# A change to a kernel

A Trainium2 kernel in raw Bass. Each change is traced through the code before it is run; then its result is given, and at the end why.

## The inputs

From the reference program:

~~~python
D_MODEL = 1024
BATCH = 1
SEQ = 1024
DEPTH = 1
DEC_BATCH = 8
DEC_SEQ = 1
PAST_LEN = 4096
PAGE_SIZE = 128
N_META = 16
SSD_HEADS = 8
SSD_HEAD_DIM = 64
SSD_WIDTH = SSD_HEADS * SSD_HEAD_DIM
SSD_GROUPS = 2
D_STATE = 64
CONV_W = 4
CONV_DIM = SSD_WIDTH + 2 * SSD_GROUPS * D_STATE
SSD_CHUNK = 128
MLA_HEADS = 8
QK_NOPE = 64
QK_ROPE = 32
QK_DIM = QK_NOPE + QK_ROPE
V_DIM = 64
MLA_WIDTH = MLA_HEADS * V_DIM
Q_LORA = 384
KV_LORA = 256
ROPE_THETA = 10000.0
Q_BLOCK = 128
ATTN_SCALE = QK_DIM ** -0.5
D_FF = -(-8 * D_MODEL // (3 * 256)) * 256
EPS = 1e-6
IN_COLS = SSD_WIDTH + CONV_DIM + SSD_HEADS + Q_LORA + KV_LORA + QK_ROPE
IN_SPLITS = (SSD_WIDTH, SSD_WIDTH + CONV_DIM, SSD_WIDTH + CONV_DIM + SSD_HEADS,
             SSD_WIDTH + CONV_DIM + SSD_HEADS + Q_LORA, IN_COLS - QK_ROPE)
kernel_name = 'hybrid_ssd_mla_meta_decoder_step'
~~~

The reference program's inputs, by name, type and shape:

~~~text
x_prompt: float32 [1, 1024, 1024]
x_sample: float32 [8, 1, 1024]
cache_kv_latent: float32 [1, 320, 128, 256]
cache_k_rope: float32 [1, 320, 128, 32]
state_conv: float32 [1, 8, 3, 768]
state_ssm: float32 [1, 8, 8, 64, 64]
page_table: int32 [8, 32]
meta_tokens: float32 [16, 1024]
attn_norm_g: float32 [1, 1024]
w_in: float32 [1, 1024, 1960]
conv_w: float32 [1, 4, 768]
conv_b: float32 [1, 768]
dt_bias: float32 [1, 8]
a_log: float32 [1, 8]
d_skip: float32 [1, 8]
ssd_norm_g: float32 [1, 512]
q_norm_g: float32 [1, 384]
w_uq: float32 [1, 384, 768]
kv_norm_g: float32 [1, 256]
w_ukv: float32 [1, 256, 1024]
q_head_g_nope: float32 [1, 64]
q_head_g_rope: float32 [1, 16]
k_head_g_nope: float32 [1, 64]
k_head_g_rope: float32 [1, 16]
mla_out_g: float32 [1, 512]
w_out: float32 [1, 1024, 1024]
ffn_norm_g: float32 [1, 1024]
w_gate: float32 [1, 1024, 2816]
w_up: float32 [1, 1024, 2816]
w_down: float32 [1, 2816, 1024]
~~~

## The kernel

This version passes the check below. Parts that the changes do not touch are left out, as marked.

~~~python
import math
from contextlib import ExitStack
import concourse.bass as bass
from concourse import mybir
F32 = mybir.dt.float32
F32R = mybir.dt.float32r
I32 = mybir.dt.int32
ALU = mybir.AluOpType
ACT = mybir.ActivationFunctionType
AXX = mybir.AxisListType.X
RMAX = bass.bass_isa.ReduceOp.max
ds = bass.ds
# ... lines 13 to 45 left out
class Steps:
    def __init__(self, sem, name):
        self.sem, self.name, self.base, self.n, self.loop = sem, name, 0, 0, None
# ... lines 49 to 70 left out
def tiles_block(nc, a, s):
    ctx = ExitStack()
    sb = lambda name, shape: ctx.enter_context(nc.sbuf_tensor("t_" + name, shape, F32))
    sems = []
    def sem(name):
        sems.append(nc.alloc_semaphore("t_" + name))
        return sems[-1]
    ps = ctx.enter_context(nc.psum_tensor("t_ps", [P, 8, 512], F32))
# ... lines 79 to 90 left out
    ident = sb("ident", [P, P])
# ... lines 92 to 161 left out
    sconv_ready sconv_copied rawn_ready rawn_copied rawl_ready rawl_copied stout_ready stout_copied""".split()
# ... lines 163 to 165 left out
    stored = {n: sem("stored_" + n) for n in "ys lat kr qT kT v odd".split()}
# ... lines 167 to 180 left out
    block = ctx.enter_context(nc.Block())
# ... lines 182 to 284 left out
    def _(pool):
# ... lines 286 to 292 left out
        pool_steps(pool, pool.memset(ident[:, :], 0.0))
        pool_steps(pool, pool.affine_select(out=ident[:, :], in_=ident[:, :], compare_op=ALU.not_equal, fill=1.0,
# ... lines 295 to 511 left out
    def _(dve):
# ... lines 513 to 534 left out
        def convolve(t, p):
# ... lines 536 to 542 left out
            for kk in range(4):
                for j in range(CT):
                    parts = [(0, C, raw[p][:, j, kk:kk + C])]
                    if odd:
                        own = raw[p][:, j, 3 + META:3 + ODD] if kk == 3 else sT[:, j, 0:CW0].rearrange("p (b k) -> p b k", k=3)[:, :, kk]
                        parts.append((META, ODD, own))
# ... lines 549 to 661 left out
    def _(pe):
# ... lines 663 to 667 left out
        def turn(dst, srcs, name):
            for d, src in zip(dst, srcs):
                ins = pe.transpose(d, src, ident[0:src.shape[0], 0:src.shape[0]])
# ... lines 671 to 804 left out
    nc.clear_and_free_semaphores(sems)
# ... lines 806 to 808 left out
class Regions:
    def __init__(self, nc, ctx):
        arena = lambda name, size: Arena(nc, ctx, name, size)
        self.n_hi = arena("n_hi", KD * (SEQ + NS))
        self.n_lo = arena("n_lo", H * T)
        self.w_hi = arena("w_hi", KM * D)
        self.w_lo = arena("w_lo", H * T)
        self.rows = arena("rows", 2 * KD * P)
        sb = lambda name, shape: ctx.enter_context(nc.sbuf_tensor("r_" + name, shape, F32))
        self.mix_g, self.ffn_g, self.mhalf, self.eps = sb("mix_g", [P, KM]), sb("ffn_g", [P, KD]), sb("mhalf", [P, 2]), sb("eps", [P, 2])
        self.ident = self.w_lo.views(KM * D)("ident", [P, P])
class Arena:
    def __init__(self, nc, ctx, name, size):
        self.nc, self.size = nc, size
        ctx.enter_context(nc.sbuf_tensor("r_" + name, [P, size], F32))
        self.base = nc.sbuf_base - 4 * size
# ... lines 825 to 831 left out
class OutWeights:
    def __init__(self, nc, ctx, regions):
        sem = lambda name: ctx.enter_context(nc.semaphore("w_" + name))
        self.raw = regions.w_lo.views()("w_raw", [P, KM, D])
        self.hi, self.lo = regions.w_hi.views()("w_hi", [P, KM, D], F32R), regions.w_lo.views()("w_lo", [P, KM, D], F32R)
        rows = regions.rows.views()
        self.ys = [rows(f"m_ys{i}", [P, SW]) for i in range(2)]
        self.at = [rows(f"m_at{i}", [P, H * VD]) for i in range(2)]
        self.lo_by_pool, self.lo_by_dve = (0, 1, 2, 4, 6), (3, 5, 7)
        self.loaded, self.hi_done, self.gains_loaded = sem("loaded"), sem("hi_done"), sem("gains_loaded")
        self.lo_done = [sem(f"lo_done{i}") for i in range(2)]
        self.rows_loaded = [sem(f"rows_loaded{i}") for i in range(2)]
    def load_rows(self, sp, s, i, t):
        R, row, att_row = (NS, T, SEQ) if t == 0 else (P, (t - 1) * P + META, (t - 1) * P)
        sp.dma_start(self.ys[i % 2][0:R, :], s["ys"][row:row + R, :]).then_inc(self.rows_loaded[i % 2], 16)
        sp.dma_start(self.at[i % 2][0:R, :], s["att"][att_row:att_row + R, :]).then_inc(self.rows_loaded[i % 2], 16)
    def high(self, act, k):
        act.activation(self.hi[:, k, :], self.raw[:, k, :], ACT.Copy).then_inc(self.hi_done, 1)
    def low(self, eng, k):
        eng.wait_ge(self.hi_done, k + 1)
        eng.tensor_tensor(out=self.lo[:, k, :], in0=self.raw[:, k, :], in1=self.hi[:, k, :].bitcast(F32),
                          op=ALU.subtract).then_inc(self.lo_done[k in self.lo_by_dve], 1)
    def wait_low(self, pe, k):
        own = self.lo_by_dve if k in self.lo_by_dve else self.lo_by_pool
        pe.wait_ge(self.lo_done[k in self.lo_by_dve], own.index(k) + 1)
class Pages:
    def __init__(self, nc, ctx, a, s, regions):
        sb = lambda name, shape, dt=F32: ctx.enter_context(nc.sbuf_tensor("p_" + name, shape, dt))
        sem = lambda name: ctx.enter_context(nc.semaphore("p_" + name))
        self.a, self.s = a, s
        self.ids = sb("ids", [1, NS * NPG], I32)
        self.latn = [region.views()(f"p_latn{i}", [P, NPG, KL]) for i, region in enumerate((regions.w_hi, regions.n_hi))]
        self.krn = [sb(f"krn{i}", [P, NPG, ROPE]) for i in range(2)]
        self.wk = sb("wk", [P, 2, H * NOPE])
        self.qn = sb("qn", [NOPE, H, NS])
        self.qr = sb("qr", [P, H, NS])
        self.ids_loaded, self.w_loaded = sem("ids_loaded"), sem("w_loaded")
        self.lat_loaded = [[sem(f"lat_loaded{i}{g}") for g in range(NG)] for i in range(2)]
    def load_ids_and_weights(self, sp):
        sp.dma_start(self.ids[:, :], self.a["page_table"].rearrange("b n -> (b n)").unsqueeze(0)).then_inc(self.ids_loaded, 16)
        ukv = self.a["w_ukv"][0].rearrange("(c p) (h x) -> p c h x", p=P, x=NOPE + VD)
        for c in range(2):
            sp.dma_start(by_head(self.wk[:, c, :], NOPE), ukv[:, c, :, 0:NOPE]).then_inc(self.w_loaded, 16)
        sp.dma_start(self.qn[:, :, :], self.s["qT"][:, 0:NOPE, T:TOK].rearrange("h d b -> d h b")).then_inc(self.w_loaded, 16)
        for j in range(GP):
            sp.dma_start(self.qr[j * ROPE:(j + 1) * ROPE, :, :],
                         self.s["qT"][:, NOPE:QK, T:TOK].rearrange("h d b -> d h b")).then_inc(self.w_loaded, 16)
        sp.wait_ge(self.ids_loaded, 16)
    def load(self, sp, b, p):
        for pg in range(NPG):
            with sp.register(f"page{b}_{pg}") as reg:
                sp.reg_load(reg, self.ids[0:1, ds(b * NPG + pg, 1)])
                page = sp.snap(reg, min_val=0, max_val=self.a["cache_kv_latent"].shape[1] - 1)
                for dst, src in ((self.latn, "cache_kv_latent"), (self.krn, "cache_k_rope")):
                    sp.dma_start(dst[p][:, pg, :],
                                 self.a[src][0, ds(page, 1), :, :].rearrange("o t d -> (o t) d")).then_inc(
                                     self.lat_loaded[p][pg // GP], 16)
# ... lines 889 to 895 stand in the diff
    for t in range(NT):
        nh = {0: 8, 1: 4, 2: 2, 3: 2}.get(t, 1)
        units += [(t, list(range(h, h + nh))) for h in range(0, H, nh)]
    for u, at in enumerate((39, 43)):
        units.insert(at, (NT, list(range(u * HT, (u + 1) * HT))))
    K = len(units)
    first_unit = [min(n for n in range(K) if units[n][0] == t) for t in range(NT)]
    last_unit = [max(n for n in range(K) if units[n][0] == t) for t in range(NT)]
    tails = [n for n in range(K) if units[n][0] == NT]
    assert all(n % 2 == 1 for n in tails)
    jobs = []
    for t in range(NT):
        own = [n for n in range(K) if units[n][0] == t]
        step = 1 if len(units[own[0]][1]) > 1 else 2
        jobs += [own[i:i + step] for i in range(0, len(own), step)]
    ending = {job[-1]: j for j, job in enumerate(jobs)}
    BACK = 5
    done_order = sorted([(job[-1] + BACK, job[-1]) for job in jobs] + [(n + 3, n) for n in tails])
    ps = ctx.enter_context(nc.psum_tensor("a_ps", [P, 8, 512], F32))
    flat = ps[:, :, :].rearrange("p b c -> p (b c)")
    q, k = regions.n_lo.views()("a_q", [QK, H, T]), regions.w_lo.views()("a_k", [QK, H, T])
    v = sb("v", [P, NT + 1, H * VD])
    prob = [sb(f"prob{i}", [P, T]) for i in range(2)]
    pt = [[sb(f"pt{i}{j}", [P, 4, P]) for j in range(3)] for i in range(2)]
    at_rows = regions.rows.views()
    oT = [at_rows(f"a_oT{i}", [P, H // 2, P]) for i in range(4)]
    ptl = sb("ptl", [META, P])
    mx = [sb(f"mx{i}", [P, H]) for i in range(4)]
    nmx = [sb(f"nmx{i}", [P, H]) for i in range(4)]
    lsum = [sb(f"lsum{t}", [P, H]) for t in range(NT)]
    ltail = sb("ltail", [P, H // HT])
    att = sb("att", [P, NT, H * VD])
    atail = sb("atail", [P, H // HT, VD])
    mask = sb("mask", [P, P])
    tmask = sb("tmask", [P, META])
    ident = sb("ident", [P, P])
    loaded = [sem(f"loaded{t}") for t in range(5)]
    load_of = [0, 1, 2, 3, 3] + [4] * (NT - 4)
    loads = [3 * 16 * load_of.count(i) for i in range(5)]
    consts, scores_ready, max_ready, exp_done = [
        sem(n) for n in ("consts", "scores_ready", "max_ready", "exp_done")]
    turned = [sem("turned_for_dve"), sem("turned_for_act")]
    copied = [sem("copied_by_dve"), sem("copied_by_act")]
    o_ready, att_done, att_stored = sem("o_ready"), sem("att_done"), sem("att_stored")
    oT_copied, back_ready = sem("oT_copied"), sem("back_ready")
    dve_steps = Steps(sem("dve_steps"), "attention dve")
    pool_steps = Steps(consts, "attention constants")
    block = ctx.enter_context(nc.Block())
    O_BANK, BACK_BANK = 2, 5
    def heads_of(j):
        return [h for n in jobs[j] for h in units[n][1]]
# ... lines 947 to 969 left out
    def _(sp):
# ... lines 971 to 976 left out
        pages.load_ids_and_weights(sp)
        pages.load(sp, 0, 0)
        pages.load(sp, 1, 1)
# ... lines 980 to 991 left out
    def _(pool):
        pool_steps(pool, pool.memset(ident[:, :], 0.0))
        pool_steps(pool, pool.affine_select(out=ident[:, :], in_=ident[:, :], compare_op=ALU.not_equal, fill=1.0,
# ... lines 995 to 1093 left out
    def _(pe):
# ... lines 1095 to 1120 left out
        def turn(n):
            pe.wait_ge(exp_done, n + 1)
            for g in range(2):
# ... lines 1124 to 1130 left out
                for c, lo in enumerate(cols):
                    ins = pe.transpose(ps[:, 6 + g, c * P:(c + 1) * P], prob[n % 2][:, lo:lo + P], ident[:, :])
                ins.then_inc(turned[g], 1)
        def values(j):
# ... lines 1135 to 1139 left out
            for w in range(len(heads_of(j)) // 2):
                pair = heads_of(j)[2 * w:2 * w + 2]
                blocks = {h: [] for h in pair}
                for n in jobs[j]:
                    for g in range(2):
                        for c, (i, h, b) in enumerate(blocks_of(n)[g]):
                            if h in pair:
                                blocks[h].append((n, g, c))
                t = units[jobs[j][0]][0]
                for b in range(t + 1):
                    for i, h in enumerate(pair):
                        n, g, c = blocks[h][b]
                        pe.wait_ge(copied[g], first_turns(n) if g == 0 else n + 1)
                        for lo in range(0, VD, QT):
                            ins = pe.matmul(ps[i * VD + lo:i * VD + lo + QT, O_BANK, w * P:(w + 1) * P],
                                            v[:, b, h * VD + lo:h * VD + lo + QT], pt[g][pt_slot(n)][:, c, :],
                                            start=(b == 0), stop=(b == t))
            ins.then_inc(o_ready, 1)
        def back(j):
            pe.wait_ge(oT_copied, j + 1)
            if j >= 1:
                pe.wait_ge(att_done, outputs(jobs[j - 1][-1]))
            for w in range(len(heads_of(j)) // 2):
                ins = pe.transpose(ps[:, BACK_BANK, w * P:(w + 1) * P], oT[j % 4][:, w, :], ident[:, :])
            ins.then_inc(back_ready, 1)
        def tail_values(n):
            u = tails.index(n)
            pe.wait_ge(oT_copied, sum(job[-1] < n for job in jobs))
            def weigh(b, w, src):
                for i in range(HT):
                    h = u * HT + i
                    ins = pe.matmul(ps[i * QT:(i + 1) * QT, O_BANK, 0:VD], src[0:w, i * QT:(i + 1) * QT],
                                    v[0:w, b, h * VD:(h + 1) * VD], start=(b == 0), stop=(b == NT))
                return ins
            pe.wait_ge(copied[0], first_turns(n))
            pe.transpose(ps[0:META, 6, 0:P], prob[n % 2][:, SEQ:T], ident[:, :]).then_inc(turned[0], 1)
            for b in range(4):
                weigh(b, P, pt[0][2][:, b, :])
            pe.wait_ge(copied[1], n + 1)
            for b in range(4):
                weigh(4 + b, P, pt[1][2][:, b, :])
            pe.wait_ge(copied[0], first_turns(n) + 1)
            weigh(NT, META, ptl).then_inc(o_ready, 1)
        pe.wait_ge(consts, 2)
        for n in range(K + BACK):
            if 2 <= n < K + 2:
                turn(n - 2)
            if n - BACK in ending:
                back(ending[n - BACK])
            if n < K:
                scores(n)
            if n - 2 in ending:
                values(ending[n - 2])
# ... lines 1193 to 1198 stand in the diff
        tail = regions.n_lo.views()
        self.HP = HP = 32
        self.a, self.s, self.ps, self.latn, self.ident = a, s, ps, pages.latn, regions.ident
        self.prob = tail("s_b_prob", [P, NPG, HP])
        self.ssq = [tail(f"s_b_ssq{i}", [P, NPG, H]) for i in range(2)]
        self.sraw = [tail(f"s_b_sraw{i}", [P, NPG, H]) for i in range(2)]
        self.rs, self.krs = tail("s_b_rs", [P, NPG, H]), tail("s_b_krs", [P, NPG])
        self.scs = [tail(f"s_b_scs{i}", [P, P]) for i in range(2)]
        self.mxp, self.mx8, self.mxd = tail("s_b_mxp", [P, H]), tail("s_b_mx8", [H, 1]), tail("s_b_mxd", [H, H])
        self.lp, self.ol, self.oLT = tail("s_b_lp", [P, H]), tail("s_b_ol", [P, KL]), tail("s_b_oLT", [P, 2, H, NS])
        self.m_all, self.l_all = tail("s_b_m_all", [1, NS * H]), tail("s_b_l_all", [1, NS * H])
        self.ones8, self.ones, self.sel = tail("s_b_ones8", [H, P]), tail("s_b_ones", [P, 1]), tail("s_b_sel", [P, H])
        self.wv = tail("s_b_wv", [P, 2, H * VD])
        self.q1, self.k1 = tail("s_b_q1", [NS, H, QK]), tail("s_b_k1", [NS, H, QK])
        self.gq, self.gk = tail("s_b_gq", [NS, QK]), tail("s_b_gk", [NS, QK])
        self.v1, self.oup = tail("s_b_v1", [NS, H * VD]), tail("s_b_oup", [NS, H * VD])
        self.mg = tail("s_b_mg", [NS, 10, H])
        self.yn, self.zn = tail("s_b_yn", [NS, SW]), tail("s_b_zn", [NS, SW])
        self.new_loaded, self.ml_moved, self.stored = sem("new_loaded"), sem("ml_moved"), sem("stored")
        names = """consts wk_hi_done wk_lo_done h_done l_done sum_done ln_done wkT_ready wkT_copied qabs_ready qabs_copied qrope_copied qab_ready t_ready tc_ready
    tc_copied k_ready sq_done red_done sc_ready sc_copied scT_ready sraw_done krsq_done krs_done ssq_done rs_ready
    f2_done mxT_ready mxd_ready mxa_ready f3_done prob_ready lp_ready o_ready ol_copied oT_ready oT_copied up_ready
    merge_in merge_exp att_done
    dec_done xd_done u_done h1_done hc_done sy_done y_gated y_squared y_rstd y_normed m_saved""".split()
        self.S = {n: sem(n) for n in names}
        self.pool_steps, self.dve_steps = Steps(sem("pool_steps"), "samples pool"), Steps(sem("dve_steps"), "samples dve")
    def out(self, ins, name):
        ins.then_inc(self.S[name], 1)
    def group_of(self, b, g):
        return b * NG + g
    M_, L_, SNEW, MT, A_, E_, LT, RL, AR, ER = range(10)
    N_NEW = 2 + 3 + 6
    def load_new(self, sp):
        a, s = self.a, self.s
        ukv = a["w_ukv"][0].rearrange("(c p) (h x) -> p c h x", p=P, x=NOPE + VD)
        for c in range(2):
            sp.dma_start(self.wv[:, c, :].rearrange("p (h x) -> p h x", x=VD), ukv[:, c, :, NOPE:]).then_inc(self.new_loaded, 16)
        sp.dma_start(self.q1[:, :, :], s["s_q"]).then_inc(self.new_loaded, 16)
        sp.dma_start(self.k1[:, :, :], s["s_k"]).then_inc(self.new_loaded, 16)
        sp.dma_start(self.v1[:, :], s["v"][T:TOK, :]).then_inc(self.new_loaded, 16)
        for dst, n in ((self.gq, "q"), (self.gk, "k")):
            sp.dma_start(dst[:, 0:NOPE], a[n + "_head_g_nope"].to_broadcast([NS, NOPE])).then_inc(self.new_loaded, 16)
            for j in range(2):
                sp.dma_start(dst[:, NOPE + j * HALF:NOPE + (j + 1) * HALF],
                              a[n + "_head_g_rope"].to_broadcast([NS, HALF])).then_inc(self.new_loaded, 16)
    def move_sums(self, sp):
        sp.wait_ge(self.S["m_saved"], NS)
        sp.wait_ge(self.S["ol_copied"], NS)
        for row, src in ((self.M_, self.m_all), (self.L_, self.l_all)):
            sp.dma_start(self.mg[:, row, :], src[0:1, :].rearrange("o (b h) -> o b h", b=NS)).then_inc(self.ml_moved, 16)
    def store(self, sp):
        sp.wait_ge(self.S["att_done"], 1)
        sp.dma_start(self.s["att"][SEQ:SEQ + NS, :], self.oup[:, :]).then_inc(self.stored, 16)
    def rstd(self, act, b, p):
        act.wait_ge(self.S["ssq_done"], b + 1)
        self.out(act.activation(self.rs[:, :, :], self.ssq[p][:, :, :], ACT.Ln), "ln_done")
        act.wait_ge(self.S["ln_done"], b + 1)
        self.out(act.activation(self.rs[:, :, :], self.rs[:, :, :], ACT.Exp, scale=-0.5), "rs_ready")
    def exponents(self, act, b, p):
        act.wait_ge(self.S["f3_done"], b + 1)
        act.wait_ge(self.S["o_ready"], b + 1)
        self.out(act.activation(self.prob[:, :, 0:H], self.sraw[p][:, :, :], ACT.Exp, scale=SCALE), "prob_ready")
    def save_ol(self, act, b):
        act.wait_ge(self.S["o_ready"], b + 2)
        act.wait_ge(self.S["oT_ready"], b + 1)
        act.activation(self.ol[:, :], self.ps[:, 7, 0:KL], ACT.Copy)
        self.out(act.activation(self.l_all[:, b * H:(b + 1) * H], self.ps[0:1, 7, KL:KL + H], ACT.Copy), "ol_copied")
    def merge_exponents(self, act):
        act.wait_ge(self.S["merge_in"], 1)
        pair = self.mg[:, self.A_:self.E_ + 1, :]
        self.out(act.activation(pair, pair, ACT.Exp, scale=SCALE), "merge_exp")
    def keep_scores(self, dve, b, p, g):
        dve.wait_ge(self.S["scT_ready"], self.group_of(b, g) + 1)
        self.out(dve.tensor_copy(self.sraw[p][:, GP * g:GP * (g + 1), :],
                                 self.ps[:, 6, 0:P].rearrange("p (j h) -> p j h", h=self.HP)[:, :, 0:H]), "sraw_done")
    def finish(self, dve, b, p, step):
        S, ps, ssq, sraw, rs, steps = self.S, self.ps, self.ssq[p], self.sraw[p], self.rs, self.dve_steps
# ... lines 1276 to 1288 left out
        if step == 2:
            dve.wait_ge(S["mxT_ready"], b + 1)
            steps(dve, dve.tensor_reduce(self.mx8[:, :], ps[0:H, 7, 0:P], AXX, ALU.max))
            self.out(dve.tensor_scalar(self.mxd[:, :], self.ident[0:H, 0:H], self.mx8[:, 0:1], None, ALU.mult), "mxd_ready")
# ... lines 1293 to 1331 left out
    def scores_back(self, pe, b, g):
# ... lines 1333 to 1336 left out
        self.out(pe.transpose(self.ps[:, 6, 0:P], self.scs[g % 2][:, :], self.ident[:, :]), "scT_ready")
    def max_turned(self, pe, b):
        pe.wait_ge(self.S["f2_done"], b + 1)
        pe.wait_ge(self.S["oT_copied"], b + 1)
        self.out(pe.transpose(self.ps[0:H, 7, 0:P], self.mxp[:, :], self.ident[:, :]), "mxT_ready")
    def max_spread(self, pe, b):
        pe.wait_ge(self.S["mxd_ready"], b + 1)
        self.out(pe.matmul(self.ps[:, 7, P:P + H], self.ones8[:, :], self.mxd[:, :], start=True, stop=True), "mxa_ready")
    def weigh(self, pe, b, p):
        pe.wait_ge(self.S["lp_ready"], b + 1)
        pe.wait_ge(self.S["oT_copied"], b + 1)
        for pg in range(NPG):
            j = pg % 4
            pe.matmul(self.ps[self.HP * j:self.HP * (j + 1), 7, 0:KL], self.prob[:, pg, :], self.latn[p][:, pg, :],
                      start=(pg < 4), stop=(pg >= NPG - 4))
        self.out(pe.matmul(self.ps[0:1, 7, KL:KL + H], self.ones[:, :], self.lp[:, :], start=True, stop=True), "o_ready")
    def gather_output(self, pe, b):
        pe.wait_ge(self.S["ol_copied"], b + 1)
        for c in range(2):
            ins = pe.matmul(self.ps[:, 7, c * H:(c + 1) * H], self.ol[:, c * P:(c + 1) * P], self.sel[:, :], start=True, stop=True)
        self.out(ins, "oT_ready")
    def up(self, pe):
        pe.wait_ge(self.new_loaded, 16 * self.N_NEW)
        pe.wait_ge(self.S["oT_copied"], NS + 1)
        for h in range(H):
            for c in range(2):
                ins = pe.matmul(self.ps[0:NS, 7, h * VD:(h + 1) * VD], self.oLT[:, c, h, :], self.wv[:, c, h * VD:(h + 1) * VD],
                                start=(c == 0), stop=(c == 1))
        self.out(ins, "up_ready")
def samples_block(nc, a, s, pages, regions, weights, d):
    ctx = ExitStack()
    sb = lambda name, shape, dt=F32: ctx.enter_context(nc.sbuf_tensor("s_b_" + name, shape, dt))
    sem = lambda name: ctx.enter_context(nc.semaphore("s_" + name))
    HP = d.HP
    BH = NS * SH
    ps = d.ps
    latn, krn, lat_loaded, w_loaded, ids_loaded = pages.latn, pages.krn, pages.lat_loaded, pages.w_loaded, pages.ids_loaded
    wk, qn, qr = pages.wk, pages.qn, pages.qr
    latT = [sb(f"latT{i}", [P, 2, GP, P]) for i in range(2)]
    krT = [sb(f"krT{i}", [GP * ROPE, P]) for i in range(2)]
    latT_hi = [sb(f"latT_hi{i}", [P, 2, GP, P], F32R) for i in range(2)]
    latT_lo = [sb(f"latT_lo{i}", [P, 2, GP, P], F32R) for i in range(2)]
    wk_hi = sb("wk_hi", [P, 2, H * NOPE], F32R)
    wk_lo = sb("wk_lo", [P, 2, H * NOPE], F32R)
    wkT = regions.rows.views()("s_b_wkT", [NOPE, H, 2, P])
    qabs = sb("qabs", [P, 2 + GP, NS, HP])
    qab = [sb(f"qab{i}", [P, 2 + GP, HP]) for i in range(2)]
    ksq = [sb(f"ksq{i}", [P, H * NOPE]) for i in range(2)]
    krsq = sb("krsq", [P, NPG, ROPE])
    krs = sb("krs", [P, NPG])
    ssq, rs, sraw, prob, scs = d.ssq, d.rs, d.sraw, d.prob, d.scs
    ident, mhalf, eps = regions.ident, regions.mhalf, regions.eps
    at_state = regions.w_lo.views()
    h0, u0 = at_state("s_b_h0", [BH, SP_, SN]), at_state("s_b_u0", [BH, SP_, SN])
    xb, Bs, Cs = sb("xb", [BH, SP_]), sb("Bs", [BH, SN]), sb("Cs", [BH, SN])
    xd = sb("xd", [BH, SP_])
    sy = sb("sy", [BH, SP_])
    dt1, dta, dec, dsk = sb("dt1", [BH, 1]), sb("dta", [BH, 1]), sb("dec", [BH, 1]), sb("dsk", [BH, 1])
    yn, zn, yj = d.yn, d.zn, sb("yj", [NS, SW])
    ysm = sb("ysm", [NS, 4])
    ssd_loaded, y_stored, y_loaded = [sem(n) for n in "ssd_loaded y_stored y_loaded".split()]
    S, pool_steps, dve_steps = d.S, d.pool_steps, d.dve_steps
    N_W, N_SSD = 3 + GP, 1 + 1 + 8 + 2 + 8 + 1
    block = ctx.enter_context(nc.Block())
    out = d.out
    def after(eng, name, n):
        if not (isinstance(n, int) and n <= 0):
            eng.wait_ge(S[name], n)
    @block.sync
    def _(sp):
        ukv = a["w_ukv"][0].rearrange("(c p) (h x) -> p c h x", p=P, x=NOPE + VD)
        sp.dma_start(h0[:, :, :], a["state_ssm"][0].rearrange("b h p n -> (b h) p n")).then_inc(ssd_loaded, 16)
        sp.dma_start(xb[:, :], s["s_x"].rearrange("b (h p) -> (b h) p", p=SP_)).then_inc(ssd_loaded, 16)
        for r in range(4):
            for dst, lo in ((Bs, 0), (Cs, P)):
                sp.dma_start(dst[r:BH:4, :], s["s_bc"][:, lo:lo + P].rearrange("b (g n) -> b g n", n=SN)).then_inc(ssd_loaded, 16)
        sp.dma_start(dt1[:, :], s["s_dt"].rearrange("b h -> (b h)").unsqueeze(1)).then_inc(ssd_loaded, 16)
        sp.dma_start(dta[:, :], s["s_dta"].rearrange("b h -> (b h)").unsqueeze(1)).then_inc(ssd_loaded, 16)
        for b in range(NS):
            sp.dma_start(dsk[b * SH:(b + 1) * SH, :], a["d_skip"].rearrange("o h -> h o")).then_inc(ssd_loaded, 16)
        sp.dma_start(zn[:, :], s["s_z"]).then_inc(ssd_loaded, 16)
        d.load_new(sp)
        for m in range(1, NS // 2):
            for p in range(2):
                b = m * 2 + p
                sp.wait_ge(S["o_ready"], b)
                sp.wait_ge(ids_loaded, 16)
                pages.load(sp, b, p)
                if b == 2:
                    sp.wait_ge(S["sy_done"], 1)
                    sp.wait_ge(y_stored, 16)
                    for k in range(KM):
                        sp.dma_start(weights.raw[:, k, :], a["w_out"][0, k * P:(k + 1) * P, :]).then_inc(weights.loaded, 16)
                if b == 3:
                    sp.wait_ge(S["qabs_copied"], 1)
                    for i in range(2):
                        weights.load_rows(sp, s, i, i + 1)
                    for k in range(KM):
                        src = a["ssd_norm_g"] if k < KM // 2 else a["mla_out_g"]
                        c = k % (KM // 2) * P
                        sp.dma_start(regions.mix_g[:, k:k + 1], src[0, c:c + P].unsqueeze(1)).then_inc(weights.gains_loaded, 16)
                    sp.dma_start(regions.ffn_g[:, :], a["ffn_norm_g"][0].rearrange("(k p) -> p k", p=P)).then_inc(weights.gains_loaded, 16)
        sp.wait_ge(S["y_normed"], 1)
        sp.dma_start(s["ys"][T:TOK, :], yn[:, :]).then_inc(d.stored, 16)
        sp.wait_ge(d.stored, 16)
    def following(b, g):
        return (b, g + 1) if g + 1 < NG else (b + 1, 0)
    @block.scalar
    def _(act):
        act.wait_ge(w_loaded, 16 * N_W)
        out(act.activation(wk_hi[:, :, :], wk[:, :, :], ACT.Copy), "wk_hi_done")
        for j in range(4):
            act.wait_ge(S["wkT_ready"], j + 1)
            out(act.activation(wkT[:, 2 * j:2 * j + 2, :, :].rearrange("p h c l -> p (h c l)"), ps[0:NOPE, j, :], ACT.Copy), "wkT_copied")
        act.wait_ge(S["consts"], 1)
# ... lines 1452 to 1489 left out
        for g in range(NG):
            slot(0, 0, g, True, False)
            if g == 1:
                act.wait_ge(ssd_loaded, 16 * N_SSD)
# ... lines 1494 to 1508 left out
    def _(pool):
        pool_steps(pool, pool.memset(ident[:, :], 0.0))
        pool.affine_select(out=ident[:, :], in_=ident[:, :], compare_op=ALU.not_equal, fill=1.0,
# ... lines 1512 to 1546 left out
        for g in range(NG):
            slot(0, 0, g, True, False)
            if g == 1:
                pool.wait_ge(ssd_loaded, 16 * N_SSD)
# ... lines 1551 to 1561 left out
        pool.dma_start(a["ssm_sample"][0].rearrange("b h p n -> (b h) p n"), h0[:, :, :]).then_inc(y_stored, 16)
# ... lines 1563 to 1567 left out
        pool.wait_ge(y_stored, 16)
        pool.dma_start(s["s_y"].rearrange("b (h p) -> (b h) p", p=SP_), sy[:, :]).then_inc(y_stored, 16)
        for g in range(NG):
            slot(NS - 1, 1, g, g + 1 < NG, True)
            if g == 0:
                pool.wait_ge(y_stored, 32)
                pool.dma_start(yn[:, :], s["s_y"]).then_inc(y_loaded, 16)
# ... lines 1575 to 1579 left out
    def _(dve):
# ... lines 1581 to 1643 left out
        for g in range(NG):
# ... lines 1645 to 1647 left out
            if g == 2:
                dve.wait_ge(y_loaded, 16)
# ... lines 1650 to 1658 left out
    def _(pe):
        pe.wait_ge(S["consts"], 1)
        pe.wait_ge(w_loaded, 16 * N_W)
        for j in range(4):
            for n in range(4):
                h, c = 2 * j + n // 2, n % 2
                ins = pe.transpose(ps[0:NOPE, j, n * P:(n + 1) * P], wk[:, c, h * NOPE:(h + 1) * NOPE], ident[:, :])
# ... lines 1666 to 1672 left out
        def turn(b, p, g):
            gg = d.group_of(b, g)
            pe.wait_ge(lat_loaded[p][g], (b - p + 2) * (GP * 16))
            page = lambda j, lo, hi: latn[p][:, GP * g + j, lo:hi]
            for bank in range(2):
                after(pe, "l_done", 2 * gg + bank - 1)
                for c in range(2):
                    for j in range(2):
                        at = (c * 2 + j) * P
                        ins = pe.transpose(ps[:, bank, at:at + P], page(2 * bank + j, c * P, (c + 1) * P), ident[:, :])
                out(ins, "t_ready")
            after(pe, "tc_copied", gg)
            out(pe.transpose(ps[:, 2, 0:P], krn[p][:, GP * g:GP * (g + 1), :].rearrange("p j d -> p (j d)"), ident[:, :]), "tc_ready")
# ... lines 1686 to 1738 left out
class UpWeights:
    def __init__(self, nc, ctx, regions):
        sem = lambda name: ctx.enter_context(nc.semaphore("u_" + name))
        self.halves = Arena(nc, ctx, "halves", 4 * KM * P)
        at_first, at_second = self.halves.views(), regions.w_hi.views()
        self.raw = regions.rows.views()("gu_raw", [P, 2, KD, P])
        self.hi, self.lo = [], []
        for i, view in enumerate((at_first, at_second)):
            self.hi.append(view(f"f_gu_hi{i}", [P, 2, KD, P], F32R))
            self.lo.append(view(f"f_gu_lo{i}", [P, 2, KD, P], F32R))
        self.loaded, self.hi_done, self.lo_done = sem("loaded"), sem("hi_done"), sem("lo_done")
# ... lines 1750 to 1758 left out
def mixing_block(nc, a, s, h, nT_hi, nT_lo, up, regions, weights, d):
    ctx = ExitStack()
    sb = lambda name, shape, dt=F32: ctx.enter_context(nc.sbuf_tensor("m_" + name, shape, dt))
    sem = lambda name: ctx.enter_context(nc.semaphore("m_" + name))
    ps = d.ps
    AW = H * VD
    LAST = NT
    mix_g, ffn_g, mhalf, eps, ident = regions.mix_g, regions.ffn_g, regions.mhalf, regions.eps, regions.ident
# ... lines 1767 to 1778 left out
    o_ready h_done h_squared h_rstd n_ready nTa_ready nTb_ready nTa_copied nTb_copied""".split()
    S = {x: sem(x) for x in names}
    pool_steps, dve_steps = Steps(sem("pool_steps"), "mixing pool"), Steps(sem("dve_steps"), "mixing dve")
    block = ctx.enter_context(nc.Block())
# ... lines 1783 to 1955 left out
    def _(pe):
        def turn_ssd(i):
# ... lines 1958 to 1960 left out
            for k in range(4):
                ins = pe.transpose(ps[:, 0, k * P:k * P + R], ys[i % 2][0:R, k * P:(k + 1) * P], ident[0:R, 0:R])
            out(ins, "ysT_ready")
        def turn_att(i):
# ... lines 1965 to 1967 left out
            for k in range(4):
                ins = pe.transpose(ps[:, 1, k * P:k * P + R], at[i % 2][0:R, k * P:(k + 1) * P], ident[0:R, 0:R])
            out(ins, "atT_ready")
        def turn_norms(i):
            R = rows(i)
            pe.wait_ge(S["n_ready"], i + 1)
            for j, name in enumerate(("nTa", "nTb")):
                after(pe, name + "_copied", i)
                for k in range(4):
                    ins = pe.transpose(ps[:, 6 + j, k * P:k * P + R], n[i % 2][0:R, (4 * j + k) * P:(4 * j + k + 1) * P],
                                       ident[0:R, 0:R])
# ... lines 1979 to 2020 left out
def ffn_block(nc, a, ps, h, nT_hi, nT_lo, up, regions):
    ctx = ExitStack()
    sb = lambda name, shape, dt=F32: ctx.enter_context(nc.sbuf_tensor("f_" + name, shape, dt))
    sem = lambda name: ctx.enter_context(nc.semaphore("f_" + name))
# ... lines 2025 to 2031 left out
    down_parts, hid_parts = regions.w_hi.views(4 * KD * P), regions.w_lo.views()
# ... lines 2033 to 2039 left out
    at_last = regions.w_lo.views(3 * 2 * COLS)
# ... lines 2041 to 2045 left out
    wd_loaded, y_stored = sem("wd_loaded"), sem("y_stored")
    names = """s_by_dve s_squared s_rstd s_turned wd_hi_done wd_lo_done gate_ready up_ready exp_done v_ready hid_hi_done hid_lo_done
    down_ready h_added consts hid_s_done sample_ready sample_done""".split()
    S = {x: sem(x) for x in names}
    dve_steps, pool_steps = Steps(sem("dve_steps"), "ffn dve"), Steps(sem("pool_steps"), "ffn pool")
    block = ctx.enter_context(nc.Block())
# ... lines 2052 to 2065 left out
    def _(sp):
# ... lines 2067 to 2083 left out
        for t in range(TILES):
            if t == 0:
                sp.wait_ge(S["sample_done"], 1)
                sp.dma_start(a["y_sample"][:, 0, :], h[0:NS, 0, :]).then_inc(y_stored, 16)
            else:
                sp.wait_ge(S["h_added"], (PARTS - 1) * TILES + t + 3)
                sp.dma_start(a["y_prompt"][0, (t - 1) * P:t * P, :], h[:, t, :]).then_inc(y_stored, 16)
        sp.wait_ge(y_stored, 16 * TILES)
    @block.gpsimd
    def _(pool):
# ... lines 2094 to 2114 left out
        pool_steps(pool, pool.tensor_tensor(out=st_s[:, 0:1], in0=st_s[:, 0:1], in1=regions.eps[0:NS, 0:1], op=ALU.add))
        out(pool.tensor_tensor(out=st_s[:, 1:2], in0=st_s[:, 0:1], in1=regions.mhalf[0:NS, 0:1], op=ALU.pow), "s_rstd")
# ... lines 2117 to 2161 left out
    def _(dve):
# ... lines 2163 to 2200 left out
        out(dve.tensor_tensor(out=nv_s[:, :, :], in0=ps[:, 6, 0:KD * NS].rearrange("p (k r) -> p k r", k=KD),
                              in1=bc(regions.ffn_g[:, :], NS, 2), op=ALU.mult), "s_by_dve")
# ... lines 2203 to 2209 left out
    def _(pe):
        def hidden(f, fi):
            for c in range(NC):
# ... lines 2213 to 2216 left out
                if known(f) and f == 0 and c == 1:
                    pe.wait_ge(S["s_by_dve"], 2)
                    for k in range(KD):
                        ins = pe.transpose(ps[:, 6, k * NS:(k + 1) * NS], n_s[:, k * P:(k + 1) * P], regions.ident[0:NS, 0:NS])
# ... lines 2221 to 2226 left out
                    for k in range(KD):
                        for w, x in ((gu_hi, nT_hi), (gu_hi, nT_lo), (gu_lo, nT_hi)):
                            ins = pe.matmul(ps[:, bank + j, 0:W], w[fi][:, j, k, :], x[:, k, cols],
                                            start=(k == 0 and w is gu_hi and x is nT_hi), stop=(k == KD - 1 and w is gu_lo))
                    out(ins, name)
        def down(i, q):
            pe.wait_ge(wd_loaded, (i + 1) * 16)
            pe.wait_ge(S["hid_s_done"], (i + 1) * 2)
            pe.wait_ge(S["h_added"], i * TILES + 1)
            pe.wait_ge(S["consts"], 1)
            for j in range(4):
                fi, c = j // 2, j % 2
                ins = pe.matmul(ps[CG * j:CG * (j + 1), 4 + 2 * (q % 2), :], hid_s[q][:, fi, :],
                                wd_raw[:, fi, c * 512:(c + 1) * 512], start=True, stop=True)
            out(ins, "down_ready")
            pe.wait_ge(S["wd_lo_done"], i + 1)
            pe.wait_ge(S["hid_lo_done"], (i + 1) * 2 * NC)
            for t in range(1, TILES):
                R, col = P, (t - 1) * P
                bank = 4 + 2 * ((q + t) % 2)
                pe.wait_ge(S["h_added"], i * TILES + t + 1)
                if known(i) and i == PARTS - 1 and t == 2:
                    for c in range(2):
                        ins = pe.matmul(ps[0:NS, c, :], sum_s[:, c, :], acc_s[:, :], start=True, stop=True)
                    out(ins, "sample_ready")
                for c in range(2):
                    cols = slice(c * 512, (c + 1) * 512)
                    for fi in range(2):
                        for x, w in ((hid_hi, wd_hi), (hid_hi, wd_lo), (hid_lo, wd_hi)):
                            ins = pe.matmul(ps[0:R, bank + c, :], x[q][:, fi, col:col + R], w[:, fi, cols],
                                            start=(fi == 0 and w is wd_hi and x is hid_hi), stop=(fi == 1 and x is hid_lo))
                out(ins, "down_ready")
        def part(i, q):
            hidden(i * 2, 0)
            if not (known(i) and i == 0):
                down(i - 1, 1 - q)
            hidden(i * 2 + 1, 1)
        parts_in_loop(pe, part, PARTS)
        down(PARTS - 1, 0)
    ctx.close()
def program(nc, a):
    d = lambda name, shape: nc.dram_tensor(name, shape, F32, kind="Internal").ap()
    s = {
        "ys": d("s_ys", (TOK, SW)), "v": d("s_v", (TOK, SW)), "qT": d("s_qT", (H, QK, TOK)), "kT": d("s_kT", (H, QK, TOK)),
        "s_z": d("s_z", (NS, SW)), "s_x": d("s_x", (NS, SW)), "s_bc": d("s_bc", (NS, 2 * P)),
        "att": d("s_att", (SEQ + NS, H * VD)), "s_dt": d("s_dt", (NS, SH)), "s_dta": d("s_dta", (NS, SH)), "s_y": d("s_y", (NS, SW)), "s_q": d("s_q", (NS, H, QK)), "s_k": d("s_k", (NS, H, QK)),
    }
    with nc.allow_non_contiguous_dma(reason="small vectors into columns"):
        tiles_block(nc, a, s)
        with ExitStack() as kept, ExitStack() as both:
            regions = Regions(nc, kept)
            weights = OutWeights(nc, kept, regions)
            with ExitStack() as early:
                pages = Pages(nc, early, a, s, regions)
                attention_block(nc, s, pages, regions)
                ps = kept.enter_context(nc.psum_tensor("sm_ps", [P, 8, 512], F32))
                d = Decode(nc, both, a, s, ps, pages, regions)
                samples_block(nc, a, s, pages, regions, weights, d)
            up = UpWeights(nc, kept, regions)
            h = kept.enter_context(nc.sbuf_tensor("h", [P, NT + 1, D], F32))
            nT_hi, nT_lo = (region.views()(name, [P, KD, SEQ + NS], F32R)
                            for name, region in (("nT_hi", regions.n_hi), ("nT_lo", regions.n_lo)))
            mixing_block(nc, a, s, h, nT_hi, nT_lo, up, regions, weights, d)
            both.close()
            ffn_block(nc, a, ps, h, nT_hi, nT_lo, up, regions)
    return s
_OUTS = [
    ("y_prompt", (1, SEQ, D)), ("y_sample", (NS, 1, D)), ("kv_latent_prompt", (1, 1, T, KL)),
    ("k_rope_prompt", (1, 1, T, ROPE)), ("conv_prompt", (1, 1, 3, CONV)), ("ssm_prompt", (1, 1, SH, SP_, SN)),
    ("kv_latent_sample", (1, NS, 1, KL)), ("k_rope_sample", (1, NS, 1, ROPE)), ("conv_sample", (1, NS, 3, CONV)),
    ("ssm_sample", (1, NS, SH, SP_, SN)),
]
def rope_table(np):
    pos = np.zeros((P, NT + 1), np.float32)
    pos[0:META, 0] = np.arange(META)
    pos[META:ODD, 0] = NPG * PAGE
    pos[:, 1:] = META + np.arange(SEQ).reshape(NT, P).T
    inv = np.float32(10000.0) ** (-np.arange(HALF, dtype=np.float32) * np.float32(2.0 / ROPE))
    ang = (pos[:, :, None] * inv.astype(np.float32)).astype(np.float64)
    return np.concatenate([np.cos(ang), np.sin(ang)], axis=-1).astype(np.float32)
def kernel(**inputs):
    import numpy as np
    import concourse.bacc as bacc
    from concourse.bass_utils import run_bass_kernel_spmd
    nc = bacc.Bacc("TRN2", target_bir_lowering=False, num_devices=1)
    arrays = {"in_" + n: np.ascontiguousarray(v) for n, v in inputs.items()}
    arrays["in_rope_table"] = rope_table(np)
    a = {}
    for n, v in arrays.items():
        a[n[3:]] = nc.dram_tensor(n, v.shape, mybir.dt.from_np(v.dtype), kind="ExternalInput").ap()
    for n, shape in _OUTS:
        a[n] = nc.dram_tensor("out_" + n, shape, F32, kind="ExternalOutput").ap()
    program(nc, a)
    r = run_bass_kernel_spmd(nc, [arrays], core_ids=[0])
    return tuple(r.results[0]["out_" + n] for n, _ in _OUTS)
~~~

## The check

Each version is built for the chip and then run in the instruction-level simulator with its race detector on. The run must end, and the outputs must be finite and agree with the reference within bounds. A version can fail by a data race, a semaphore race, a deadlock, NaN or inf, wrong values, a read of memory that it has not written, or a refusal by the build. The simulator fills memory that was never written with NaN and refuses most reads of bytes that still belong to an earlier tile. The race detector takes semaphore waits and drains, with what follows from them, as order. Queue order serves between TensorE's matmuls and transposes, except in the row-tile case below; on another engine it does not order a compute instruction's write after an earlier compute instruction's read, whatever the distance. It also counts as data races, when nothing orders them, two engines on one PSUM bank and 32-partition quadrant, reads included; two matmuls from different row tiles of one tiling mode into one bank and quadrant; and two Pool instructions in which different Q7 cores both read or both write the same 16 partitions, the cores being counted from each operand's start partition. A wait on an engine's compute instruction covers its earlier compute instructions. Most reads of SBUF or PSUM bytes last written under another tensor's name are refused, padding included.

## Change 1, to the kernel above

~~~diff
--- before.py
+++ after.py
@@ -889,7 +889,10 @@
 def attention_block(nc, s, pages, regions):
     ctx = ExitStack()
     sb = lambda name, shape, dt=F32: ctx.enter_context(nc.sbuf_tensor("a_" + name, shape, dt))
-    sem = lambda name: ctx.enter_context(nc.semaphore("a_" + name))
+    sems = []
+    def sem(name):
+        sems.append(nc.alloc_semaphore("a_" + name))
+        return sems[-1]
     HT = 4
     QT = 32
     units = []
@@ -1193,6 +1196,7 @@
             if n - 2 in tails:
                 tail_values(n - 2)
     ctx.close()
+    nc.clear_and_free_semaphores(sems)
 class Decode:
     def __init__(self, nc, ctx, a, s, ps, pages, regions):
         sem = lambda name: ctx.enter_context(nc.semaphore("s_" + name))
~~~

### Trace

1. Inventory.
   - Hunk 1, in `attention_block`: `sem` stops entering `nc.semaphore("a_" + name)` into `ctx`. It calls `nc.alloc_semaphore("a_" + name)` and appends the handle to a new list `sems`.
   - Hunk 2: after `ctx.close()`, `nc.clear_and_free_semaphores(sems)` is added.
   - No buffer, PSUM bank, shape, index, wait or increment changes.

2. Semaphores covered by the list. The printed calls create `loaded0..4` (5), `consts`, `scores_ready`, `max_ready`, `exp_done` (4), `turned` (2), `copied` (2), `o_ready`, `att_done`, `att_stored` (3), `oT_copied`, `back_ready` (2) and `dve_steps` (1). That makes 19. `pool_steps` reuses `consts` and adds none. Each call runs once, so `sems` holds 19 distinct handles. Could one be cleared twice? `Steps(consts, ...)` does not call `sem`, so no.

3. Is the handle usable where the old one was? The old form gave the value of `enter_context`. The new one gives the value of `nc.alloc_semaphore`. `tiles_block` prints the same helper, and its handles go into `stored = {n: sem("stored_" + n) ...}`, so the type serves. The name `sems` is not rebound in any printed line of `attention_block`; lines 947 to 1093 are only partly visible.

4. Number live at once. Before, 19 were held until `ctx.close()`; after, 19 are held until the next statement. Nothing is allocated between the two, and `Decode` is constructed only after `attention_block` returns. The peak stays the same.

5. Order at the close. `block = ctx.enter_context(nc.Block())` is entered after every printed tensor and semaphore. `ctx.close()` therefore leaves the block first and releases the tensors next. The clear is emitted after that, outside the block. No wait of the attention block on `exp_done`, `copied` or the rest is emitted behind the clear. How strongly block exit joins the engines is something the Trainium skill does not say.

6. Could a DMA still increment a cleared semaphore? The users would be `loaded` and `att_stored`. `loads = [3 * 16 * load_of.count(i) ...]` gives full counts of 48, 48, 48, 96 and 240 (NT = 8, so `load_of` has four 4s plus the initial entries). Correction: `load_of = [0, 1, 2, 3, 3] + [4] * 4` has nine entries, so the counts are 48, 48, 48, 96 and 192. These are totals that match complete waits. The waits themselves are in left-out lines.

7. `att_stored`: does anything require its completion inside the block? At b == 3, `samples_block` runs `weights.load_rows(sp, s, i, i + 1)`, which reads `s["att"]` rows 0 to 255 with no wait on an attention semaphore. Since `att_stored` is local, the stores behind those rows have to be complete by the end of the attention block in the passing kernel. For later rows the same local semaphore is the only printed completion signal. The line of the wait is among 971 to 991, unseen and unchanged.

8. Page loads known to cross the block end are `pages.load(sp, 0, 0)` and `pages.load(sp, 1, 1)`. They increment `lat_loaded`, made in `Pages` by `ctx.enter_context(nc.semaphore("p_" + name))` on `early`. These 8 are not in `sems`. `ids_loaded` and `w_loaded` (later waited for as `16 * N_W`) are not in it either, and they keep their values for `samples_block`. A clear limited to the list leaves them alone.

9. Reuse after the free. `Decode` may receive the freed numbers, for example for `wk_hi_done`, and SP soon increments `ssd_loaded` in `samples_block`. Would an increment beat the clear? The same sequence stands at `tiles_block` followed by `Regions`, `Pages` and `attention_block`: a clear of the list, then fresh semaphores with early SP DMA increments. Lines 806 to 808, just behind that clear, are left out, so a barrier there cannot be excluded. Inside the helper, the ordering is not printed. This remains a possible semaphore race, not an established one.

10. Data order between attention and samples, such as `regions.w_lo` going from `a_k` to `s_b_h0`, came from block exit and still does. No printed line of the diff removes a wait or the `Block`.

11. Weighing. Wrong values from stale counts would require the clear to be missing, and it is present. Deadlock would require clearing a live semaphore, and the list excludes those of `Pages` and `OutWeights`. The riskiest point is a freed number incremented by `samples_block` near the clear. It leans on `nc.clear_and_free_semaphores(sems)` standing behind the exit of the block. The forecast is a pass, with a semaphore race as the main alternative.

Verdict before the run: it passes the check (chance of passing: 73 in 100).

### Result

The version failed with a semaphore race.

~~~text
SemaphoreRace: Activation (I-8585) increments semaphore 129:s_wk_hi_done from 0 to 1 but is not ordered after Pool (I-5978), which cleared it: on hardware the increment may land before that and be discarded.
~~~

## Trying a fix

Step 9 found it: semaphore 129, freed by the new last line and reissued as s_wk_hi_done, is incremented by Activation I-8585 with no order after Pool's clear I-5978. Every engine must be held behind the clear, so a barrier there covers all 19 numbers.

~~~diff
--- before.py
+++ after.py
@@ -1198,4 +1198,5 @@
     ctx.close()
     nc.clear_and_free_semaphores(sems)
+    nc.all_engine_barrier()
 class Decode:
     def __init__(self, nc, ctx, a, s, ps, pages, regions):
~~~

The barrier makes each engine wait until Pool has passed the clear, so Activation's first increment of s_wk_hi_done and every other reuse of the 19 numbers come after it. The page loads still in flight count on lat_loaded, which is not in the list. The risks are that no printed line calls this barrier, and that an attention DMA increment might be unordered before the clear. The clear itself already ran without complaint, so a pass is likely. Chance of passing: 91 in 100.

The patched version passed the check.

The pass confirms that order behind the clear was missing. `nc.all_engine_barrier()` cures the fault and keeps the explicit clear. "Every engine must be held" is too strong: it would do to order each increment of a reused number, and each wait on one that could still read the old count, after the clear. The clear in `tiles_block` needs the same order; lines 806 to 808 are left out. The patched version was not run on a chip.

## Why change 1 failed

The message gives the rule: an increment of a reused number must be ordered after its clear. `w_loaded`, fed by SP, and the block's exit, ahead of the clear, do not give that order. What protected the `nc.semaphore` form before is not printed.

The Trainium skill's overview says engines run in parallel and synchronize only through semaphores. A chip could therefore lose the increment, and a waiter on it would hang (not run).

The trace in hindsight. Step 9 reached the place and even named `wk_hi_done`. It then let the question rest on the sequence after `tiles_block` and on a barrier that might exist there, and step 11 forecast a pass because the clear stands "behind the exit of the block". That is order before the clear; what was needed was order after it. The one line that the patched version adds supplies it.

The printed lines pointed to the gap, though the bodies of the clear and of `nc.Block()` are not printed: `Decode` allocates the next semaphores after the free, and Activation's only wait before its first increment is on `w_loaded`. Step 9 looked at SP and `ssd_loaded` and did not follow Activation. Step 5 likewise checked only attention's waits, not the first users of the freed numbers.

Step 11 ties a deadlock to clearing a live semaphore; an increment lost to a late clear could cause one too. It also says that wrong values from stale counts would require the clear to be missing, which is false: a wait on a reused number that runs before the clear could pass on the old count. Step 8 counts 8 `lat_loaded` semaphores. With 32 pages and groups of 4, `NG` is 8, and two lists make 16.

To carry over. When a change clears and frees semaphores between blocks, find which later semaphores can take those numbers and check that each engine's first increment of them, and each wait on them that could still read the old count, is ordered after the clear. The end of the block in front of the clear does not give that order.
